# A change to a kernel

A Trainium2 kernel in raw Bass. Each change is traced through the code before it is run; then its result is given, and at the end why.

## The inputs

From the reference program:

~~~python
D_MODEL = 1024
BATCH = 1
SEQ = 512
DEPTH = 2
GRID_W = 64
CTX_LEN = 256
CHUNK = 128
A_HEADS = 4
A_HEAD_DIM = 128
A_W = A_HEADS * A_HEAD_DIM
B_GROUPS = 4
B_GROUP_DIM = 128
B_W = B_GROUPS * B_GROUP_DIM
AB_IN = 3 * A_W + 2 * B_W
AB_OUT = A_W + B_W
C_HEADS = 16
C_KV_HEADS = 4
C_GROUP = C_HEADS // C_KV_HEADS
C_HEAD_DIM = 64
C_Q_W = C_HEADS * C_HEAD_DIM
C_KV_W = C_KV_HEADS * C_HEAD_DIM
C_IN = 2 * C_Q_W + 2 * C_KV_W
WINDOW = 128
Q_BLOCK = 128
ROPE_BASE = 10000.0
NORM_EPS = 1e-6
NEG_INF = -1e30
N_EVEN = (DEPTH + 1) // 2
N_ODD = DEPTH // 2
DEPTH_2 = 1
N_META = 16
SSD_HEAD_DIM = 64
SSD_INNER = D_MODEL
SSD_HEADS = SSD_INNER // SSD_HEAD_DIM
SSD_GROUPS = 2
SSD_STATE = 128
SSD_CONV = 4
SB_HEAD_DIM = 64
SB_WIDTH = D_MODEL
SB_HEADS = SB_WIDTH // SB_HEAD_DIM
MIX_WIDTH = SSD_INNER + SB_WIDTH
D_FF = 256 * ((8 * D_MODEL // 3 + 255) // 256)
FFN_CONV = 3
EPS = 1e-6
XBC_WIDTH = SSD_INNER + 2 * SSD_GROUPS * SSD_STATE
OFF_Z = 0
OFF_XBC = OFF_Z + SSD_INNER
def setup_inputs(seed=0):
    out = dict(first_inputs(seed))
    for name, value in second_inputs(seed + 1).items():
        if name != "x":
            out[name + "_2"] = value
    return out
def setup_inputs(seed=0):
    import zlib
    import numpy as np
    out = dict(_drawn_inputs(seed))
    spreads = {}
    factors = {'ctx': 2.9,
     'norm_g': 5.743,
     'v_norm_g': 8.0,
     'spatial_b': 8.0,
     'sink_logit': 8.0,
     'ssd_conv_b_2': 6.845,
     'ffn_conv_b_2': 8.0}
    for name, (base, spread) in spreads.items():
        noise = np.random.default_rng([zlib.crc32(name.encode()), seed]).standard_normal(out[name].shape)
        drawn = base * np.exp(spread * noise) if base else spread * noise
        out[name] = __import__('jax').numpy.asarray(drawn.astype(out[name].dtype))
    for name, factor in factors.items():
        out[name] = (out[name] * factor).astype(out[name].dtype)
    return out
~~~

## The kernel

This version passes the check below. Parts that the changes do not touch are left out, as marked.

~~~python
from contextlib import ExitStack
import numpy as np
import concourse.bass as bass
from concourse import mybir
ALU = mybir.AluOpType
ACT = mybir.ActivationFunctionType
AX = mybir.AxisListType
F32 = mybir.dt.float32
F32R = mybir.dt.float32r
P = 128
D = 1024
KC = D // P
S = 512
CTX = 256
META = 16
SX = S + CTX
T2 = META + S
PAD = P - META
TP = PAD + T2
NT = TP // P
# ... lines 21 to 78 left out
def shape_constants():
# ... lines 80 to 84 left out
    before = np.where(r[None, :] < r[:, None], 0.0, NEG)
# ... lines 86 to 100 left out
    first, n = {}, 0
    for name, v in parts.items():
        first[name] = n
        n += v.shape[1]
    return np.ascontiguousarray(np.concatenate(list(parts.values()), 1).astype(np.float32)), first
CONST_FIRST = shape_constants()[1]
def two_blocks(nc, x, c, ctx, c_ctx, norm_g, ada_w, ada_b, w_in_ab, v_norm_g, spatial_w, spatial_b,
               w_out_ab, w_in_c, sink_logit, w_out_c, final_g, meta_tokens_2, mix_pre_g_2, w_in_2,
# ... lines 109 to 112 left out
    with stack:
# ... lines 114 to 133 left out
        before = sb("before", [P, P])
# ... lines 135 to 196 left out
        xn_hi, xn_lo, zs, xbc = plan(("xn_hi", [P, KC, T2], F32R), ("xn_lo", [P, KC, T2], F32R),
                                     ("zs", [P, KC, TP]), ("xbc", [P, XC + 1, TP]))
        ys_hi, ys_lo = plan(("ys_hi", [P, KC, T2], F32R), ("ys_lo", [P, KC, T2], F32R),
                            start=stage0 + 2 * size([P, KC, T2]) + size([P, KC, TP]))
        mixer = stage0 + 4 * size([P, KC, T2]) + size([P, KC, TP])
        assert size([P, XC + 1, TP]) <= 2 * size([P, KC, T2])
# ... lines 203 to 217 left out
        v_sb, sb_relu, sb_neg, sb_sum, sb_wT = plan(
            ("v_sb", [P, 2, NT, P]), ("sb_relu", [P, SB_BUFS, T2]), ("sb_neg", [P, SB_BUFS, T2]),
            ("sb_sum", [P, SB_BUFS, T2]), ("sb_wT", [P, SB_BUFS, NT, P]), start=mixer)
        q_odd, = plan(("q_odd", [P, 2, T2]), start=mixer + sum(
            size(shape) for shape in ([P, 2, NT, P], [P, SB_BUFS, T2], [P, SB_BUFS, T2], [P, SB_BUFS, T2], [P, SB_BUFS, NT, P])))
# ... lines 223 to 237 left out
        gemm_ps = [bank(0, 2), bank(2, 2)]
# ... lines 239 to 241 left out
        names = """vec_in x_in consts_in small_in dft_in vec_turned cols_ready cond_zeros cond_ready cond_wide group_ready x_turned ctx_ready x_ready
            vec2_in ada_rows rows_taken rows_turned ada1_in ada_acc hot_ready ada_summed ada_taken ada_sums mod_ready mod1_ready gate1_ready fill_ready raw0 raw1 split_half split slab_done evac0 evac1 slab_taken
# ... lines 244 to 248 left out
            chunk_e seg_ready seg_e ssd_operands ssd_y ssd_state ssd_used
            z_evac seg_sub z_silu gated gated_sq ysb_sq ysb_last mix_sums mix_scales mix_sqrt mix_rows mix_a mix_b post_scales sb_evac sb_vt sb_v sb_scores sb_in sb_l sb_d sb_wr sb_wt sb_wc sb_o sb_y
# ... lines 251 to 271 left out
        def two(ap):
            return ap.rearrange("p (h n) -> p h n", h=2)
# ... lines 274 to 281 left out
        NORMS = {
            "l0": (0, TILES_XC, 0, sq0, hp0), "l1": (1, TILES_XC, 0, sq1, hp1),
            "sbn": (None, TILES_2, PAD, sq2, hp2),
            "post": (2, TILES_2, PAD, sq2, hp2), "ffn": (3, TILES_2, PAD, sq3, hp3),
            "fin": (4, TILES_2, PAD, sq4, hp4)}
# ... lines 287 to 297 left out
        PRE_ROWS = pair_ps[0][:, PAD:TP]
# ... lines 299 to 318 left out
        SBU = [(0, 0)] + [(par, blk) for blk in range(1, NT) for par in range(2)]
# ... lines 320 to 328 left out
        def sb_out(u):
            m, v = divmod(u, len(SBU))
            return NT * m + (v + 1) // 2
# ... lines 332 to 336 left out
        def sb_norm(i):
            if isinstance(i, int) and i == 0:
                return {6: 0, 15: 1}
            if isinstance(i, int):
                return {}
            return {3: 0, 9: 1, 15: 2}
        def sb_norm_chunk(i, j):
            return j if isinstance(i, int) else 3 * i + (j - 1)
        def gated_rows(k):
            return zs[:, k, PAD:TP]
        MIX_PS = {5: 1, 6: 0, 7: 2, 0: 1, 1: 0, 2: 1, 3: 0, 4: 1}
        def mix_ps(k):
            return (gemm_ps + pair_ps[1:])[MIX_PS[k]]
# ... lines 350 to 371 left out
        def sb_live(i, u):
            return u < SBN and not (u < 0 and isinstance(i, int) and i == 0)
        def sb_wait(eng, what, per, i, n):
            if not isinstance(i, int) or per * i + n > 0:
# ... lines 376 to 382 left out
        def _(sp):
# ... lines 384 to 422 left out
            def stream(name, src, begin=0, end=None, beside=None):
                u = 2 if SLABS[name] % 2 == 0 else 1
                g0 = SLAB0[name]
                def load(i, j):
                    if not (isinstance(i, int) and g0 + j + u * i < 2):
                        sp.wait_ge(s["split"], g0 + j - 1 + u * i)
                    sp.dma_start(raw[:, (g0 + j) % 2, :, :], src(i, j)).then_inc(s_raw[(g0 + j) % 2], 16)
                def step(i):
                    for j in range(u):
                        load(i, j)
                    if beside:
                        beside(i)
                end = SLABS[name] // u if end is None else end
                if end - begin == 1:
                    step(begin)
                    return
                with sp.Fori(begin, end) as i:
                    step(i)
            def plain(w, c0):
                return lambda i, j: cols_of(w)[:, :, bass.ds(i * 2 * P + (j * P + c0), P)]
            def ada_beside(layer, c0, it0, ring, dma_sems):
                w = ada_w[layer].rearrange("(h k p) n -> p h k n", p=P, k=KH)
                def load(i):
                    for h in range(ADA_RING):
                        sp.wait_ge(s["ada_acc"], ADA_RING * it0 + h + 1 + ADA_RING * i)
                        sp.dma_start(ring[:, h, :, :], w[:, h, :, bass.ds(i * ADA_W + c0, ADA_W)])\
                          .then_inc(dma_sems[h], 16)
                return load
            stream("uv", plain(w_in_ab, 0), 0, 1)
            sp.wait_ge(s["mod_ready"], 1)
            stream("uv", plain(w_in_ab, 0), 1, 3, ada_beside(0, 2 * D - ADA_W, -1, ada_ring, s_ada_in))
            stream("uv", plain(w_in_ab, 0), 3, 4, ada_beside(1, -3 * ADA_W, -1, ada_ring, s_ada_in))
            stream("ga", plain(w_in_ab, 1024), beside=ada_beside(1, ADA_W, 3, ada_ring, s_ada_in))
            stream("xb", plain(w_in_ab, 1536), beside=ada_beside(1, 3 * ADA_W, 5, ada_ring, s_ada_in))
            stream("gb", plain(w_in_ab, 2048))
            sp.wait_ge(s["ada_summed"], 1)
            f = CONST_FIRST["dft_ch"]
            sp.dma_start(dft_ch[:, :], consts[:, f:f + 2 * P]).then_inc(s["dft_in"], 16)
            f = CONST_FIRST["dft_seq"]
            sp.dma_start(dft_seq[:, :, :, :].rearrange("p a b n -> p (a b n)"),
                         consts[:, f:f + 2 * S * S // P]).then_inc(s["dft_in"], 16)
            sp.wait_ge(s["ada_sums"], 1)
# ... lines 465 to 476 stand in the diff
            stream("kv", plain(w_in_c, 1024))
            stream("gc", plain(w_in_c, 1536))
            stream("wo_c", plain(w_out_c, 0))
            stream("dt", lambda i, j: cols_of(w_in_2)[:, :, OFF_DT:OFF_DT + P])
            stream("xbc", plain(w_in_2, OFF_XBC))
            stream("z", plain(w_in_2, 0))
            g0 = SLAB0["sb"]
            with sp.Fori(0, 4) as i:
                for j in range(6):
                    sp.wait_ge(s["split"], g0 + j - 1 + 6 * i)
                    c0 = (OFF_Q, OFF_K, OFF_V)[j % 3] + (j // 3) * P
                    sp.dma_start(raw[:, (g0 + j) % 2, :, :], cols_of(w_in_2)[:, :, bass.ds(i * 2 * P + c0, P)])\
                      .then_inc(s_raw[(g0 + j) % 2], 16)
            wo2 = w_out_2.rearrange("(h k p) n -> p h k n", h=2, p=P)
            g0 = SLAB0["wo_2"]
            for j, (h, k) in enumerate(MIX_SLABS):
                sp.wait_ge(s["split"], g0 + j - 1)
                sp.dma_start(raw[:, (g0 + j) % 2, :, :], wo2[:, h, :, k * P:(k + 1) * P])\
                  .then_inc(s_raw[(g0 + j) % 2], 16)
            g0 = SLAB0["up"]
            with sp.Fori(0, FC) as i:
                for h in range(2):
                    sp.wait_ge(s["split"], g0 + h - 1 + 2 * i)
                    sp.dma_start(raw[:, (g0 + h) % 2, :, :], cols_of(w_up_2)[:, :, bass.ds(i * P + h * FF, P)])\
# ... lines 501 to 503 left out
            with sp.Fori(0, KC // 2) as i:
                for j in range(2 * len(DOWN)):
                    k0, n = DOWN[j % len(DOWN)]
                    sp.wait_ge(s["split"], g0 + j - 1 + 2 * len(DOWN) * i)
                    sp.dma_start(raw[:, (g0 + j) % 2, 0:n, :],
                                 wd[:, k0:k0 + n, bass.ds(i * 2 * P + j // len(DOWN) * P, P)])\
# ... lines 510 to 515 left out
        def _(pool):
# ... lines 517 to 529 left out
            def slab(i, j, before_it):
                pool.wait_ge(s_raw[j], 16 * i + 16)
                if before_it:
                    pool.wait_ge(s["slab_done"], 2 * i + j - 1)
                split(j)
            def slab_pairs(begin, end):
                with pool.Fori(begin, end) as i:
# ... lines 537 to 551 left out
            for r, copy in ((at_or_after, masks[:, 0, :]), (at_or_before, masks[:, 1, :]), (ident, ident_r[:, :])):
                staged(nc.gpsimd.tensor_scalar(copy, r[:, :], 1.0, 0.0, ALU.mult, ALU.add))
# ... lines 554 to 572 left out
            def gate(k):
                staged(nc.gpsimd.tensor_tensor(gated_rows(k), gated_rows(k), xbc[:, k, PAD:TP], ALU.mult))
# ... lines 575 to 584 left out
            def ysb_square(m):
                pool.wait_ge(s["sb_y"], NT * (m + 1) + 1)
                gather_square(m, ysb[:, m, :], mix_sq[:, 1, :], s["ysb_sq"])
            for g in range(-2, 24):
                slab((g0 + 3 + g) // 2, (g0 + 3 + g) % 2, True)
                if g == 0:
                    pool.wait_ge(s["ssd_used"], NT + 1)
# ... lines 592 to 605 left out
        def _(act):
# ... lines 607 to 626 left out
            def block_squares(name, i, parts, gemm_name=None):
                k0, _, _, sq, _ = NORMS[name]
                for j in range(2):
# ... lines 630 to 634 left out
                    for src, c0, n in parts(bass.ds(2 * i + j, 1)):
                        ins = nc.scalar.activation(sq[:, j:j + 1, c0:c0 + n], src, ACT.Square)
                    ins.then_inc(s["sq"], 1)
            def stream_squares(name, gemm_name, parts):
                with act.Fori(0, KC // 2) as i:
                    block_squares(name, i, parts, gemm_name)
                norm_std(name)
            def norm_hi(name):
                _, _, _, _, hp = NORMS[name]
                hi, _, c = OPERAND[name]
                for k in range(KC):
                    act.wait_ge(s["hp"], HP0[name] + k + 1)
                    for _, c0, n, _, shift in norm_sources(name, k):
                        if shift is None:
                            ins = nc.scalar.copy(hi[:, c + k, c0:c0 + n], hp[:, k % 3, c0:c0 + n])
# ... lines 650 to 653 left out
            def evacuate(name, dst, src, func, squares=None, late=0):
                n, b0 = SLABS[name] // PER[name], BLOCK0[name]
                u = 2 if n % 2 == 0 else 1
                if n == 1:
                    act.wait_ge(s["slab_done"], block_done(name, 1))
                    nc.scalar.activation(dst(0), src(gemm_ps[b0 % 2]), func).then_inc(s_evac[b0 % 2], 1)
                    return
                with act.Fori(0, n // u) as i:
                    for j in range(u):
                        act.wait_ge(s["slab_done"], block_done(name, j + 1) + (late if j == 0 else 0) + u * PER[name] * i)
                        nc.scalar.activation(dst(i * u + j), src(gemm_ps[(b0 + j) % 2]), func)\
# ... lines 665 to 676 left out
            act.sem_inc(s["z_evac"], 1)
# ... lines 678 to 683 left out
            nc.scalar.copy(cond_w[:, :, 0:2], cond[:, :, :]).then_inc(s["cond_wide"], 1)
            def take_rows(j):
                act.wait_ge(s["ada_rows"], j + 1)
                nc.scalar.copy(m_rows[:, j * 4 * P:(j + 1) * 4 * P], ada_rows_at(j)).then_inc(s["rows_taken"], 1)
            nc.scalar.preload_act_table_set("sqrt_and_others")
            take_rows(0)
            for k in range(0, KC, 2):
                act.wait_ge(s["x_turned"], KC + k // 2 + 1)
                nc.scalar.copy(ctxT[:, k:k + 2, :].rearrange("p k n -> p (k n)"), bank(k // 2 % 4))\
# ... lines 693 to 702 left out
            def zdst(b0):
                return lambda b: zT[:, bass.ds(b + b0, 1), :]
# ... lines 705 to 711 left out
            for g in range(4):
# ... lines 713 to 715 left out
                nc.scalar.copy(pq[:, :, :], ps[:, 4 * 512:7 * 512].rearrange("p (t n) -> p t n", t=SX // P))\
# ... lines 717 to 720 left out
            for k in range(KC):
                if k == 0:
                    act.wait_ge(s["slab_done"], SLAB0["wo_ab"])
# ... lines 724 to 727 left out
                nc.scalar.copy(op_hi[:, k, :], y0_chunk(k)).then_inc(s["op_hi"], 1)
# ... lines 729 to 732 left out
            evacuate("q", lambda b: q_t[:, bass.ds(b, 1), :], narrow, ACT.Copy)
            evacuate("kv", lambda b: kv_t[:, bass.ds(b, 1), :], wide, ACT.Copy)
            evacuate("gc", lambda b: g_t[:, bass.ds(b, 1), :], narrow, ACT.Silu)
            def sink_column(par, head):
                nc.scalar.copy(att_scores(par, 0)[:, 0:1], sink_raw[:, head:head + 1]).then_inc(s["sink_col"], 1)
# ... lines 738 to 751 left out
            def copy_turned(u):
                act.wait_ge(s["att_out"], NS + u + 1 - PT_BUFS)
                act.wait_ge(s["p_turned"], u + 1)
                nc.scalar.copy(pT[:, u % PT_BUFS, 0:S], bank(0)).then_inc(s["p_copied"], 1)
            def gated_hi(k):
                act.wait_ge(s["att_gate"], PER_PAIR * (k + 1))
                nc.scalar.copy(op_hi[:, k, 0:S], g_t[:, k, :]).then_inc(s["op_hi"], 1)
# ... lines 759 to 786 left out
            nc.scalar.copy(xn_hi[:, :, 0:META], meta_n[:, :, :]).then_inc(s["meta_hi"], 1)
            for k in range(KC):
                act.wait_ge(s["hp"], HP0["pre"] + k + 1)
                nc.scalar.copy(xn_hi[:, k, META:T2], hp2[:, k % 3, META:T2]).then_inc(s["op_hi"], 1)
            def halves(ps_):
                return seg2(ps_)
            def conv_silu(b, j):
                act.wait_ge(s["conv_in"], b + 1)
                nc.scalar.activation(xbc[:, bass.ds(b, 1), PAD:TP], conv[:, j:j + 1, :], ACT.Silu)\
                  .then_inc(s["conv_done"], 1)
            g0, b0 = SLAB0["xbc"], BLOCK0["xbc"]
            def xbc_pair(i, silu):
                for j in range(2):
                    act.wait_ge(s["slab_done"], g0 + j + 1 + 2 * i)
                    nc.scalar.copy(two(xbc[:, bass.ds(2 * i + j, 1), PAD:TP].rearrange("p a n -> p (a n)")),
                                   halves(gemm_ps[(b0 + j) % 2])).then_inc(s_evac[(b0 + j) % 2], 1)
                    if silu:
                        conv_silu(2 * i + j - 2, j)
            evacuate("dt", lambda b: two(xbc[:, XC, PAD:TP]), halves, ACT.Copy)
            nc.scalar.preload_act_table_set("natural_log_exp_and_others")
            act.wait_ge(s["small_in"], SMALL)
            steps(nc.scalar.activation(neg_a[:, :], a_log[:, :], ACT.Exp))
            act.wait_ge(s["dt_e"], 1)
            steps(nc.scalar.activation(dtm[0:16, 2, :], dtm[0:16, 1, :], ACT.Exp))
            steps.wait()
            nc.scalar.activation(dtm[0:16, 1, :], dtm[0:16, 2, :], ACT.Ln, bias=1.0).then_inc(s["dt_l"], 1)
            nc.scalar.preload_act_table_set("silu_and_others")
            xbc_pair(0, False)
            with act.Fori(1, XC // 2) as i:
                xbc_pair(i, True)
# ... lines 817 to 826 stand in the diff
                if kind == 0:
                    for half in range(2):
                        h = slice(HEAD * half, HEAD * half + HEAD)
                        ins = nc.scalar.activation(two(qs[m][h, half, :]), seg2(gemm_ps[0][h, :]), ACT.Copy,
                                                   scale=ATT_SCALE)
                else:
                    ins = nc.scalar.copy(two((ks, vs)[kind - 1][:, m, :]), seg2(gemm_ps[0]))
                ins.then_inc(s["sb_evac"], 1)
            def clear_other(m):
                for half in range(2):
                    h = slice(HEAD * (1 - half), HEAD * (2 - half))
                    nc.scalar.copy(qs[m][h, half, :], zeros[h, 0:1].to_broadcast([HEAD, T2]))
            def chunk_in(i, j):
                act.wait_ge(s["ssd_used"], max(j, 1) + 2 * i)
                back = bass.ds(i * 2 * P + j * P, P)
                nc.scalar.copy(xst[j % 2][:, :, :], xbc[:, 0:XC, back]).then_inc(s["chunk_in"], 1)
                nc.scalar.copy(dt_t[0:16, :], xbc[0:16, XC, back]).then_inc(s["chunk_in"], 1)
            def chunk(i, j, more):
                for g in range(2):
                    act.wait_ge(s["chunk_acs"], 2 * j + g + 1 + 4 * i)
                    nc.scalar.activation(cexp[:, 8 * g:8 * g + 8, :].rearrange("p h l -> p (h l)"), bank(2, 2),
                                         ACT.Exp).then_inc(s["chunk_e"], 1)
# ... lines 849 to 855 stand in the diff
                    take(0, 0, g0 + 1)
                act.wait_ge(s["dec_in"], j + 1 + 2 * i)
                nc.scalar.activation(dec[:, :], acs[:, :], ACT.Exp).then_inc(s["dec_ready"], 1)
                for g in range(2):
# ... lines 860 to 876 stand in the diff
            act.wait_ge(s["ssd_used"], NT + 1)
            clear_other(1)
            def sb_logs(i, u):
                m, par, blk, nq, q0, nk, buf = sb_unit(u)
                neg = sb_neg[0:nq, buf, 0:nk]
                act.wait_ge(s["sb_in"], SBN * i + u + 1)
                nc.scalar.activation(neg, neg, ACT.Exp).then_inc(s["sb_l"], 1)
                act.wait_ge(s["sb_l"], 2 * SBN * i + 2 * u + 1)
                nc.scalar.activation(neg, neg, ACT.Ln, bias=1.0).then_inc(s["sb_l"], 1)
            def sb_iteration(i, last):
                for u in range(sb_steps(last)):
                    if sb_live(i, u - 2):
                        m, par, blk, nq, q0, nk, buf = sb_unit(u - 2)
                        w_ps, a = sb_bank(u - 2), sb_tile(u - 2, 1)
                        sb_wait(act, "sb_o", 2 * NT, i, sb_out(u - 2 - SB_BUFS) + 1)
                        act.wait_ge(s["sb_wt"], SBN * i + u - 1)
                        ins = nc.scalar.copy(sb_wT[0:META, buf, 0, 0:nq], w_ps[0:META, 0:nq])
                        if blk:
                            ins = nc.scalar.copy(sb_wT[:, buf, 1:1 + blk, :].rearrange("p a n -> p (a n)"),
# ... lines 896 to 901 left out
                    if u in sb_norm(i):
# ... lines 903 to 905 left out
                        nc.scalar.activation(ys_hi[:, bass.ds(sb_norm_chunk(i, j), 1), :],
                                             zs[:, bass.ds(sb_norm_chunk(i, j), 1), PAD:TP], ACT.Identity,
                                             scale=cols[:, 0, bass.ds(sb_norm_chunk(i, j) + COL["ssd_norm"], 1)])\
# ... lines 909 to 914 left out
                    if u in SB_TAKE and (u <= len(SBU) or not last):
                        m, kind, g = SB_TAKE[u]
                        take(m, kind, g0 + 3 + g + 1 + 6 * i)
# ... lines 918 to 920 left out
            def take_mix(k, src):
                nc.scalar.copy(two(mixT[:, k, :]), halves(src)).then_inc(s["mix_a"], 1)
            def take_early(k):
                act.wait_ge(s["slab_done"], g0m + k + 1)
# ... lines 925 to 927 left out
                take_mix(k, gemm_ps[0])
            sb_logs(0, 0)
            sb_iteration(0, False)
            with act.Fori(1, SB_PAIRS // 2 - 1) as i:
# ... lines 932 to 934 left out
            act.wait_ge(s["sb_y"], SB_PAIRS * NT + 1)
# ... lines 936 to 941 left out
            for n, k in enumerate(MIX_ORDER):
                if k >= MIX_EARLY:
                    act.wait_ge(s["slab_done"], g0m + KC + n + 1)
# ... lines 945 to 951 left out
            nc.scalar.activation(stat[:, 0:NT], mix_n[:, 30:35], ACT.Sqrt).then_inc(s["std"], 1)
# ... lines 953 to 959 left out
            with act.Fori(0, FC) as i:
# ... lines 961 to 963 left out
                nc.scalar.copy(f_hi[:, bass.ds(i, 1), :], fgl[:, :].unsqueeze(1)).then_inc(s["ffn_hi"], 1)
            evacuate("down", lambda b: two(fT[:, bass.ds(b, 1), :].rearrange("p a n -> p (a n)")), halves,
                     ACT.Copy, ("fin", fT))
            for t in range(1, S // P, 2):
                act.wait_ge(s["out_turned"], t + 1)
                nc.scalar.copy(y_out[:, t, :], (gemm_ps + pair_ps)[t][:, :]).then_inc(s["out_ready_act"], 1)
        @block.vector
        def _(dve):
# ... lines 972 to 987 left out
            def stream_adds(name):
                clear_sum(name)
                with dve.Fori(0, KC // 2) as i:
# ... lines 991 to 1067 left out
            with dve.Fori(0, ADA_B0) as i:
                steps.begin(i, 2 * KC)
                for h in range(ADA_RING):
                    dve.wait_ge(s_ada_in[h], 16 + 16 * i)
                    ada_products(h, ada_ring[:, h, :, :], lambda c_: ada_acc[:, bass.ds(i, 1), c_, :].rearrange("p a n -> p (a n)"))
# ... lines 1073 to 1097 left out
            def fourier_gate(g):
                dve.wait_ge(s["seq_dft"], g + 1)
                f_ps = gemm_ps[g % 2]
# ... lines 1101 to 1129 left out
            def add_gated(name, layer, with_ctx, norm):
                b0 = BLOCK0[name]
                clear_sum(norm)
                def blocks(i, adds):
                    for j in range(2):
                        dve.wait_ge(s["slab_done"], block_done(name, j + 1) + 2 * i)
                        o = gemm_ps[(b0 + j) % 2]
                        gate = mod[:, bass.ds(2 * i + (24 * layer + 2 * KC + j), 1), :]
                        x_k = xT[:, bass.ds(2 * i + j, 1), META:T2]
                        ins = nc.vector.scalar_tensor_tensor(x_k, o[:, 0:S].unsqueeze(1), gate[:, 0, 0:1], x_k,
                                                             ALU.mult, ALU.add)
                        if with_ctx:
                            c_k = ctxT[:, bass.ds(2 * i + j, 1), :]
# ... lines 1143 to 1149 left out
                with dve.Fori(1, KC // 2) as i:
# ... lines 1151 to 1165 left out
            with dve.Fori(0, KC) as i:
                steps.begin(i, 5)
                q_k = q_t[:, bass.ds(i, 1), :]
# ... lines 1169 to 1257 left out
            for k in range(KC):
                b = BLOCK0["wo_c"] + k
                dve.wait_ge(s["slab_done"], block_done("wo_c", k + 1))
                nc.vector.scalar_tensor_tensor(lat(k), gemm_ps[b % 2][:, 0:S], mod[:, 24 + 2 * KC + k, 0:1], lat(k),
# ... lines 1262 to 1304 left out
            steps(nc.vector.memset(xbc[:, :, 0:PAD], 0.0))
            steps(nc.vector.memset(prev[:, :], 0.0))
            all_evacuated(dve, "dt")
            dtr = xbc[0:16, XC, PAD:TP]
# ... lines 1309 to 1321 left out
            with dve.Fori(0, XC // 2) as i:
                steps.begin(i, 2 * (taps - 1))
                for j in range(2):
                    xk = xbc[:, bass.ds(2 * i + j, 1), :]
                    def w_col(k):
                        return cols[:, 1, bass.ds(2 * i + (j + XC * k), 1)]
                    dve.wait_ge(s_evac[(b0 + j) % 2], 2 + (b0 + j) // 2 + i)
                    dve.wait_ge(s["conv_done"], 2 * i + j + 1)
                    steps(nc.vector.tensor_scalar(conv[:, j:j + 1, :], xk[:, :, PAD:TP], w_col(taps - 1),
                                                  cols[:, 1, bass.ds(2 * i + (j + VEC_B["conv_b"]), 1)],
                                                  ALU.mult, ALU.add))
                    for k in range(1, taps):
                        steps.wait()
                        o = conv[:, j:j + 1, k:T2]
                        ins = nc.vector.scalar_tensor_tensor(o, xk[:, :, PAD:TP - k], w_col(taps - 1 - k), o,
# ... lines 1337 to 1344 left out
            dve.sem_inc(s["ssd_used"], 1)
# ... lines 1346 to 1359 left out
            def chunk(i, j, more):
# ... lines 1361 to 1394 left out
                if more:
                    chunk_start(i, j + 1)
                dve.wait_ge(s["ssd_y"], j + 1 + 2 * i)
                ins = nc.vector.tensor_tensor(xbc[:, 0:KC, bass.ds(i * 2 * P + j * P, P)], xst_t[:, 0:KC, :],
                                              pair_ps[0][:, :].rearrange("p (k l) -> p k l", k=KC), ALU.add)
                if not more:
                    ins.then_inc(s["ssd_used"], 1)
# ... lines 1402 to 1407 left out
                nc.vector.tensor_tensor(prev[:, :], prev[:, :], pair_ps[1][:, :], ALU.add).then_inc(s["ssd_used"], 1)
            chunk_start(0, 0)
            with dve.Fori(0, NT // 2) as i:
                steps.begin(i, 2 * 14)
                for j in range(2):
                    chunk(i, j, True)
                steps.end(NT // 2)
            chunk(NT // 2, 0, False)
            dve.wait_ge(s["ssd_used"], NT + 1)
# ... lines 1417 to 1428 left out
            def sb_iteration(i, last):
                for u in range(sb_steps(last)):
                    if u - 1 in sb_norm(i):
                        j = sb_norm(i)[u - 1]
                        if not isinstance(i, int) or j:
# ... lines 1434 to 1437 left out
                        nc.vector.scalar_tensor_tensor(ys_lo[:, bass.ds(sb_norm_chunk(i, j), 1), :],
                                                       zs[:, bass.ds(sb_norm_chunk(i, j), 1), PAD:TP],
                                                       cols[:, 0, bass.ds(sb_norm_chunk(i, j) + COL["ssd_norm"], 1)],
                                                       ys_hi[:, bass.ds(sb_norm_chunk(i, j), 1), :].bitcast(F32),
                                                       ALU.mult, ALU.subtract)\
                          .then_inc(s["op_ready"], 1)
                    if sb_live(i, u - SB_SKEW) and sb_outputs(u - SB_SKEW):
# ... lines 1445 to 1447 left out
                        dve.wait_ge(s["sb_o"], 2 * NT * i + h + 1)
                        o = sb_bank(u - SB_SKEW)[:, 0:n].unsqueeze(1)
                        nc.vector.tensor_copy(ysb[:, bass.ds(2 * i + m, 1), q0:q0 + n], o).then_inc(s["sb_y"], 1)
# ... lines 1451 to 1461 left out
                    if u % len(SBU) == 1 and u < SBN:
                        m = u // len(SBU)
                        dve.wait_ge(s["sb_vt"], 2 * i + m + 1)
                        steps(nc.vector.tensor_copy(v_sb[0:META, m, 0, :], gemm_ps[0][0:META, 0:P]))
                        steps(nc.vector.tensor_copy(v_sb[:, m, 1:NT, :].rearrange("p t n -> p (t n)"),
                                                    gemm_ps[0][:, P:NT * P]))
# ... lines 1468 to 1473 left out
            with dve.Fori(1, SB_PAIRS // 2 - 1) as i:
# ... lines 1475 to 1487 left out
            dve.wait_ge(s["slab_done"], SLAB0["wo_2"])
# ... lines 1489 to 1511 left out
            for n, k in enumerate(MIX_ORDER):
                if k < MIX_EARLY:
                    dve.wait_ge(s["slab_done"], SLAB0["wo_2"] + KC + n + 1)
                    nc.vector.tensor_tensor(two(mixT[:, k, :]), two(mixT[:, k, :]), seg2(mix_ps(k)), ALU.add)\
# ... lines 1516 to 1518 left out
            nc.vector.scalar_tensor_tensor(mix_n[:, 30:35], pair_ps[1][:, 0:NT], 1.0 / D, mix_n[:, 15:20],
# ... lines 1520 to 1527 left out
            with dve.Fori(0, FC) as i:
                steps.begin(i, 4)
                def w_col(k):
                    return cols[:, 2, bass.ds(i + FC * k, 1)]
                dve.wait_ge(s["slab_done"], g0 + 1 + 2 * i)
                steps.wait()
                nc.vector.tensor_tensor(two(gp[:, 2:2 + T2]), seg2(gemm_ps[b0 % 2]), two(rstd_ffn[:, :]), ALU.mult)\
                  .then_inc(s_evac[b0 % 2], 1)
                dve.wait_ge(s_evac[b0 % 2], 2 + b0 // 2 + i)
                steps(nc.vector.tensor_scalar(gacc[:, :], gp[:, 2:2 + T2], w_col(2),
                                              cols[:, 1, bass.ds(i + VEC_B["ffn_b"], 1)], ALU.mult, ALU.add))
# ... lines 1539 to 1547 left out
                dve.wait_ge(s["slab_done"], g0 + 2 + 2 * i)
                nc.vector.tensor_tensor(two(fgl[:, :]), seg2(gemm_ps[(b0 + 1) % 2]), two(gacc[:, :]), ALU.mult)\
# ... lines 1550 to 1553 left out
                steps(nc.vector.tensor_tensor(f_lo[:, bass.ds(i, 1), :], fgl[:, :].unsqueeze(1),
                                              f_hi[:, bass.ds(i, 1), :].bitcast(F32), ALU.subtract))
# ... lines 1556 to 1561 left out
            for t in range(0, S // P, 2):
                dve.wait_ge(s["out_turned"], t + 1)
                nc.vector.tensor_copy(y_out[:, t, :], (gemm_ps + pair_ps)[t][:, :]).then_inc(s["out_ready"], 1)
        @block.tensor
        def _(pe):
# ... lines 1567 to 1584 left out
            def products(o, hi, lo, w_h, w_l, kn, k0, segs, first, last, slab_end=True, ready=None, rest=None):
                for k in range(kn):
# ... lines 1587 to 1590 left out
                    a, z = first and k == 0, last and k == kn - 1
# ... lines 1592 to 1597 left out
                if slab_end:
                    ins.then_inc(s["slab_done"], 1)
            def gemm(name, hi, lo, segs, ready=None, cuts=((0, KC),), beside=None):
# ... lines 1601 to 1603 left out
                def body(i, ready=None):
                    for jb in range(u):
                        b = b0 + jb
                        pe.wait_ge(s_evac[b % 2], 1 + b // 2 + (i if u == 2 else 0))
                        for h, (k0, kn) in enumerate(cuts):
# ... lines 1609 to 1611 left out
                            products(gemm_ps[b % 2], hi, lo, w_hi[:, slot, :, :], w_lo[:, slot, :, :], kn, k0, segs,
# ... lines 1613 to 1617 left out
                if n > u:
                    with pe.Fori(1, n // u) as i:
# ... lines 1620 to 1713 left out
            for g in range(4):
# ... lines 1715 to 1736 left out
                o = gemm_ps[g % 2]
# ... lines 1738 to 1813 left out
            def values(st, part):
# ... lines 1815 to 1821 left out
                elif att_lasts(2 * st + 2):
# ... lines 1823 to 1851 left out
            ins.then_inc(s["pre_sums"], 1)
            pe.wait_ge(s["pre_scales"], 2)
            for t, (c0, n) in enumerate(TILES_2):
                ins = mm(PRE_ROWS[:, c0:c0 + n], pre_r[0:n, 4 + t:5 + t].to_broadcast([n, P]), ident[0:n, 0:n],
                         start=True, stop=True)
            ins.then_inc(s["pre_rows"], 1)
            for t, (c0, n) in enumerate(TILES_X):
                ins = mm(FINAL_ROWS[:, c0:c0 + n], pre_r[:, t:t + 1].to_broadcast([P, P]), ident[:, :],
                         start=True, stop=True)
            ins.then_inc(s["final_rows"], 1)
            gemm("dt", xn_hi, xn_lo, SEG_2, ready=OP_DONE["y1"])
            gemm("xbc", xn_hi, xn_lo, SEG_2)
            all_evacuated(pe, "xbc")
            def slab_chunk(slot, k):
                products(gemm_ps[0], xn_hi, xn_lo, w_hi[:, slot, k:k + 1, :], w_lo[:, slot, k:k + 1, :], 1, k,
                         SEG_2, k == 0, k == KC - 1, k == KC - 1)
            g0z = SLAB0["z"]
            def z_chunks(t, j, k0, k1):
                for k in range(k0, k1):
                    if k == 0:
# ... lines 1872 to 1886 stand in the diff
                for k in range(KC):
                    nc.tensor.transpose(bank(2, 2)[:, k * P:(k + 1) * P], xst[j % 2][:, k, :], ident[:, :])
                for g in range(2):
                    nc.tensor.transpose(pair_ps[1][:, g * P:(g + 1) * P], xst[j % 2][:, KC + g, :], ident[:, :])
                nc.tensor.transpose(pair_ps[1][:, 2 * P:2 * P + H], dt_t[0:H, :], ident[0:H, 0:H])\
                    .then_inc(s["chunk_turned"], 1)
            def chunk(i, j, more):
                xst_t, xdt_t, t = xst[j % 2], xdt[j % 2], 2 * i + j
                pe.wait_ge(s["chunk_scaled"], j + 1 + 2 * i)
                for g in range(2):
                    if g:
                        pe.wait_ge(s["seg_sub"], 2 * j + 1 + 4 * i)
                    for h in range(8):
                        ins = mm(bank(2, 2)[:, h * P:(h + 1) * P], adt[:, 8 * g + h:8 * g + h + 1].to_broadcast([P, P]),
                                 tri[:, :], start=True, stop=True)
                    ins.then_inc(s["chunk_acs"], 1)
                    if g == 0:
                        pe.wait_ge(s["ssd_used"], j + 1 + 2 * i)
                        mm(pair_ps[1][:, S:S + H], tri[:, :], adt[:, :], start=True, stop=True)
                        mm(pair_ps[1][:, S + H:S + 2 * H], ones[:, :], adt[:, :], start=True, stop=True)
                        for c in range(2):
                            ins = mm(pair_ps[1][:, S + P + c * P:S + 2 * P + c * P], xst_t[:, KC + c, :],
# ... lines 1909 to 1921 stand in the diff
                for h in range(H):
                    o = pair_ps[0][HEAD * (h % 2):HEAD * (h % 2) + HEAD, (h // 2) * P:(h // 2 + 1) * P]
                    mm(o, xdt_t[:, h * HEAD:(h + 1) * HEAD], seg[:, h, :], start=True, stop=False)
                    ins = mm(o, prev[:, h * HEAD:(h + 1) * HEAD], cexp[:, h, :], start=False, stop=True)
                ins.then_inc(s["ssd_y"], 1)
                if not more:
                    return
                pe.wait_ge(s["chunk_b"], j + 2 + 2 * i)
                for g in range(2):
                    ins = mm(pair_ps[1][:, g * S:(g + 1) * S], b_tok[:, j % 2, g * P:(g + 1) * P],
                             xdd[:, g * S:(g + 1) * S], start=True, stop=True)
                ins.then_inc(s["ssd_state"], 1)
            chunk_turn(0, 0)
            with pe.Fori(0, NT // 2) as i:
                for j in range(2):
                    chunk(i, j, True)
            chunk(NT // 2, 0, False)
            g0 = SLAB0["sb"]
            def sb_chunk(i, g, k):
                if k == 0:
                    pe.wait_ge(s["split"], g0 + 3 + g + 1 + 6 * i)
                    if g % 3:
                        pe.wait_ge(s["sb_evac"], 3 + g + 6 * i)
# ... lines 1945 to 1951 stand in the diff
                pe.wait_ge(s["sb_evac"], 3 * m + 2 + 6 * i)
                held = [w + u // SBN * SBN for w in SB_HELD[u % SBN]]
                outputs = [w for w in held if sb_outputs(w)]
                turned = [w for w in held if not sb_outputs(w)]
                if outputs:
                    sb_wait(pe, "sb_y", 2 * NT, i, sb_out(outputs[-1]) + 2)
                if turned:
                    sb_wait(pe, "sb_wc", SBN, i, turned[-1] + 1)
                z_ps = sb_bank(u)
                if blk == 0:
                    pe.sem_inc(s["pe_gate"], 1)
                    for half in range(2):
                        ins = mm(z_ps[32 * half:32 * half + 32, 0:META], qs[m % 2][:, half, 0:32],
                                 ks[:, m % 2, 0:META], start=True, stop=True)
                else:
                    q_u = qs[m % 2][:, par, q0:q0 + nq]
                    if SB_BANKS[u % SBN][1] == 1:
                        ins = mm(z_ps[:, 0:nk], q_u, ks[:, m % 2, 0:nk], start=True, stop=True)
                    else:
                        mm(z_ps[:, S - META:S], q_u, ks[:, m % 2, 0:META], start=True, stop=True)
                        ins = mm(z_ps[:, S:S + blk * P], q_u, ks[:, m % 2, META:nk], start=True, stop=True)
                ins.then_inc(s["sb_scores"], 1)
            g0m = SLAB0["wo_2"]
            def mix_products(n, k0, k1):
                h, k = MIX_SLABS[n]
                o = gemm_ps[0] if n < MIX_EARLY else mix_ps(k)
                if k0 == 0:
                    pe.wait_ge(s["split"], g0m + n + 1)
                hi, lo = ((ys_hi, ys_lo), (xn_hi, xn_lo))[h]
                slot = (g0m + n) % 2
                products(o, hi, lo, w_hi[:, slot, k0:k1, :], w_lo[:, slot, k0:k1, :], k1 - k0, k0, SEG_2,
                         k0 == 0 and (h == 0 or k < MIX_EARLY), k1 == KC and (h == 1 or k < MIX_EARLY), k1 == KC,
                         ready=OP_DONE["ssd"] if n == KC else None)
            def mix_early(c, n):
                for c in range(c, c + n):
                    if c == 0:
                        pe.wait_ge(s["sb_v"], SB_PAIRS)
                        pe.wait_ge(s["op_ready"], OP_DONE["ssd"])
                    elif c % KC == 0:
# ... lines 1991 to 1999 stand in the diff
                        if j < chunks:
                            sb_chunk(i, chunk // KC, chunk % KC)
                            chunk += 1
                        if j == 0 and sb_scored(u + 1, last):
                            sb_scores(i, u + 1)
                    if tail:
                        mix_early(early, MIX_STEP // 2)
                    if u % len(SBU) == 1 and u < SBN:
                        m = u // len(SBU)
                        pe.wait_ge(s["sb_evac"], 3 * m + 3 + 6 * i)
                        for t in range(NT):
                            n, c0 = (META, 0) if t == 0 else (P, META + (t - 1) * P)
                            ins = nc.tensor.transpose(gemm_ps[0][0:n, t * P:(t + 1) * P], vs[:, m, c0:c0 + n],
                                                      ident[:, :])
                        ins.then_inc(s["sb_vt"], 1)
                    if sb_live(i, u - 1):
                        m, par, blk, nq, q0, nk, buf = sb_unit(u - 1)
                        o = sb_bank(u - 1)
                        pe.wait_ge(s["sb_wr"], SBN * i + u)
# ... lines 2019 to 2051 left out
            with pe.Fori(1, SB_PAIRS // 2 - 1) as i:
                sb_iteration(i, False)
            sb_iteration(SB_PAIRS // 2 - 1, True)
            pe.wait_ge(s["sb_y"], SB_PAIRS * NT + 1)
# ... lines 2056 to 2061 left out
            mm(sums[:, 0:2 * NT], zeros[:, :], zeros[:, 0:2 * NT], start=True, stop=True)
# ... lines 2063 to 2065 left out
            mix_sum(NT, mix_sq[:, 1, :])
            pe.wait_ge(s["ysb_last"], 1)
            mix_sum(NT, sq2[:, 0, :]).then_inc(s["mix_sums"], 1)
# ... lines 2069 to 2089 left out
            for first in range(0, S // P, 2):
                for k in range(KC):
                    pe.wait_ge(s["norm_done"], 16 + (k + 1 if first == 0 else KC))
                    for t in range(first, first + 2):
                        ins = nc.tensor.transpose((gemm_ps + pair_ps)[t][:, k * P:(k + 1) * P],
# ... lines 2095 to 2097 left out
INPUTS = ["x", "c", "ctx", "c_ctx", "norm_g", "ada_w", "ada_b", "w_in_ab", "v_norm_g", "spatial_w", "spatial_b",
          "w_out_ab", "w_in_c", "sink_logit", "w_out_c", "final_g", "meta_tokens_2", "mix_pre_g_2", "w_in_2",
# ... lines 2100 to 2112 left out
def build(nc, inputs):
    arrays, args = {}, []
    for name in INPUTS:
# ... lines 2116 to 2118 left out
        elif name not in ("ada_w", "meta_tokens_2"):
# ... lines 2120 to 2127 left out
~~~

## The check

Each version is built for the chip and then run in the instruction-level simulator with its race detector on. The run must end, and the outputs must be finite and agree with the reference within bounds. A version can fail by a data race, a semaphore race, a deadlock, NaN or inf, wrong values, a read of memory that it has not written, or a refusal by the build. The simulator fills memory that was never written with NaN and refuses most reads of bytes that still belong to an earlier tile.

## Change 1, to the kernel above

~~~diff
--- before.py
+++ after.py
@@ -465,12 +465,12 @@
             sp.dma_start(sw[:, :, :], spatial_w.rearrange("h q p -> q h p")).then_inc(s["small_in"], 16)
             sp.dma_start(s_bias[:, :, :], spatial_b.partition_broadcast(P)).then_inc(s["small_in"], 16)
             stream("wo_ab", plain(w_out_ab, 0))
-            stream("q", plain(w_in_c, 0), 0, 1)
+            stream("q", plain(w_in_c, 0), 0, 2)
             sp.wait_ge(s["op_ready"], OP_DONE["l1"])
             w_gate = ada_w[1].rearrange("(h k p) n -> p h k n", p=P, k=KH)
             for h in range(ADA_RING):
                 sp.dma_start(ada_ring1[:, h, :, :], w_gate[:, h, :, 3 * D - ADA_W:3 * D]).then_inc(s["ada1_in"], 16)
-            stream("q", plain(w_in_c, 0), 1)
+            stream("q", plain(w_in_c, 0), 2)
             for name, dst in (("cos", cos), ("sin", sin)):
                 f = CONST_FIRST[name]
                 sp.dma_start(dst[:, :], consts[:, f:f + S]).then_inc(s["consts_in"], 16)
@@ -817,10 +817,9 @@
             for j in range(2):
                 conv_silu(XC - 2 + j, j)
             g0z = SLAB0["z"]
-            def take_z(t, j):
-                act.wait_ge(s["slab_done"], g0z + j + 1 + 2 * t)
-                nc.scalar.copy(two(zs[:, bass.ds(2 * t + j, 1), PAD:TP].rearrange("p a n -> p (a n)")),
-                               halves(gemm_ps[0])).then_inc(s["z_evac"], 1)
+            def take_z(n):
+                act.wait_ge(s["slab_done"], g0z + n + 1)
+                nc.scalar.copy(two(zs[:, n, PAD:TP]), halves(gemm_ps[0])).then_inc(s["z_evac"], 1)
             g0 = SLAB0["sb"]
             def take(m, kind, done):
                 act.wait_ge(s["slab_done"], done)
@@ -849,7 +848,7 @@
                     if g == 0 and more:
                         chunk_in(i, j + 1)
                 if more:
-                    take_z(2 * i + j, 0)
+                    take_z(2 * (2 * i + j) + 1)
                 else:
                     act.wait_ge(s["ssd_used"], NT)
                     clear_other(0)
@@ -860,17 +859,16 @@
                     act.wait_ge(s["seg_ready"], 2 * j + g + 1 + 4 * i)
                     nc.scalar.activation(seg[:, 8 * g:8 * g + 8, :], seg[:, 8 * g:8 * g + 8, :], ACT.Exp)\
                       .then_inc(s["seg_e"], 1)
-                if more:
-                    take_z(2 * i + j, 1)
-                else:
+                if more and 2 * i + j < NT - 2:
+                    take_z(2 * (2 * i + j) + 2)
+                elif not more:
                     take(0, 1, g0 + 2)
             act.wait_ge(s["dt_ready"], 1)
             chunk_in(0, 0)
             nc.scalar.preload_act_table_set("natural_log_exp_and_others")
-            with act.Fori(0, NT // 2) as i:
-                for j in range(2):
-                    chunk(i, j, True)
-            chunk(NT // 2, 0, False)
+            take_z(0)
+            for t in range(NT):
+                chunk(t // 2, t % 2, t < NT - 1)
             act.wait_ge(s["z_evac"], KC + 1)
             nc.scalar.activation(zs[:, :, PAD:TP], zs[:, :, PAD:TP], ACT.Silu).then_inc(s["z_silu"], 1)
             nc.scalar.preload_act_table_set("natural_log_exp_and_others")
@@ -1872,15 +1870,13 @@
                         pe.wait_ge(s["split"], g0z + j + 1 + 2 * t)
                         pe.wait_ge(s["z_evac"], j + 1 + 2 * t)
                     slab_chunk((g0z + j) % 2, k)
+            z_chunks(0, 0, 0, KC)
             H = 16
             def first_chunks(g, k0, k1):
                 for k in range(k0, k1):
                     if k == 0:
                         pe.wait_ge(s["split"], SLAB0["sb"] + 3 + g + 1)
-                        if g > -3:
-                            pe.wait_ge(s["sb_evac"], 3 + g)
-                        else:
-                            pe.wait_ge(s["z_evac"], KC + 1)
+                        pe.wait_ge(s["sb_evac"], 3 + g)
                     slab_chunk((SLAB0["sb"] + 3 + g) % 2, k)
             def chunk_turn(i, j):
                 pe.wait_ge(s["chunk_in"], 2 * j + 2 + 4 * i)
@@ -1909,13 +1905,13 @@
                                      xst_t[:, KC + 2 + c, :], start=True, stop=True)
                         ins.then_inc(s["chunk_sums"], 1)
                     if more:
-                        z_chunks(t, 0, 4 * g, 4 * g + 4)
+                        z_chunks(t, 1, 4 * g, 4 * g + 4)
                     else:
-                        first_chunks(-3, 4 * g, 4 * g + 4)
+                        first_chunks(-2, 4 * g, 4 * g + 4)
                 if not more:
-                    first_chunks(-2, 0, KC)
+                    first_chunks(-1, 0, KC)
                 else:
-                    z_chunks(t, 1, 0, KC)
+                    z_chunks(t, 2, 0, KC)
                     pe.wait_ge(s["seg_sub"], 2 * j + 2 + 4 * i)
                     chunk_turn(i, j + 1)
                 pe.wait_ge(s["ssd_operands"], j + 1 + 2 * i)
@@ -1945,7 +1941,6 @@
                     else:
                         pe.wait_ge(s["sb_v"], 1 + g // 3 + 2 * i)
                 slab_chunk((g0 + 3 + g) % 2, k)
-            first_chunks(-1, 0, KC // 2)
             pe.wait_ge(s["ssd_used"], NT + 1)
             def sb_scores(i, u):
                 m, par, blk, nq, q0, nk, buf = sb_unit(u)
@@ -1991,9 +1986,12 @@
                         pe.wait_ge(s["mix_a"], c // KC)
                     mix_products(c // KC, c % KC, c % KC + 1)
             def sb_iteration(i, last):
-                chunk = -4
+                first = isinstance(i, int) and i == 0
+                chunk = 0 if first else -4
                 for u in range(sb_steps(last)):
                     chunks = SB_CHUNKS.get(u, 0) if u <= len(SBU) or not last else 0
+                    if first and u == 0:
+                        chunks = 0
                     tail = last and u in MIX_TAIL
                     early = (u - MIX_TAIL[0]) * MIX_STEP
                     for j in range(max(chunks, 1)):
~~~

### Trace

1. Hunks in order.
   - SP: `stream("q", ..., 0, 2)` then `2`. This moves q slabs 2 and 3 ahead of the `op_ready` wait. It touches `raw` and `split`.
   - ACT: `take_z(n)` takes one integer index and waits `slab_done` g0z+n+1. It writes `zs[:, n]` from `gemm_ps[0]` and raises `z_evac`.
   - ACT `chunk`: the first take is now z slab 2t+1, and the second is 2t+2 only for t < NT-2.
   - ACT loop: `take_z(0)` first, then five unrolled chunks.
   - PE: `z_chunks(0, 0, 0, KC)` before the chunks. `first_chunks` always waits on `sb_evac`.
   - PE `chunk`: `z_chunks(t, 1, ...)` and `z_chunks(t, 2, ...)`. In the last chunk, g=-2 replaces -3 inside the g loop and -1 replaces -2 after it.
   - PE: the half slab `first_chunks(-1, 0, KC // 2)` is removed.
   - PE `sb_iteration`: the first iteration starts at chunk 0 and runs no slab chunks at u=0.

2. Sizes: T2 = 528, TP = 112+528 = 640, NT = 5, KC = 8. z has eight slabs. Chunks t = 0..3 run with `more`, and t = 4 is `chunk(2, 0, False)`.

3. SP, stream q. Can SP now block before `op_ready`?
   - Slab q2 waits `split` >= g0+1 and q3 waits g0+2, so q0 and q1 must have been split.
   - The Pool `slab` asks `slab_done` >= index-1. For q1 that is g0, the end of wo_ab, which precedes the l1 norm and needs no q product.
   - The ring loads for `ada_ring1` still follow the same `op_ready` wait.
   - Whatever Pool does between those slabs is left out. On the printed lines there is no cycle here.
   - The two loops cover 0..1 and 2..3, four pairs and eight slabs. The `raw` waits keep their form, two slabs behind.

4. z slabs, start. `act.sem_inc(s["z_evac"], 1)` gives 1.
   - PE slab 0 waits `z_evac` >= 1, which passes. All of slab 0 goes into `gemm_ps[0]`, after `all_evacuated(pe, "xbc")`. ACT `take_z(0)` waits g0z+1 and raises `z_evac` to 2.
   - `take_z(0)` sits after `chunk_in(0, 0)`, whose `ssd_used` >= 1 comes from the DVE `sem_inc`. Neither depends on the PE chunk loop.

5. t=0. PE g=0 sends its acs products, and then `z_chunks(0, 1, 0, 4)` waits `z_evac` >= 2, met by `take_z(0)`.
   - g=1 waits `seg_sub` >= 1, sends acs and finishes slab 1, so `slab_done` is g0z+2.
   - ACT has passed both `chunk_acs` waits by then, and `take_z(1)` raises `z_evac` to 3.
   - PE `z_chunks(0, 2, 0, KC)` waits 3. After `seg_e`, ACT `take_z(2)` waits g0z+3, which that slab gives.
   - The take waited on inside the g loop, `take_z(0)`, came from before this chunk. That matters for step 8.

6. Middle trip t=2: inside the g loop PE waits `z_evac` >= 6, given by `take_z(4)` in chunk 1's second half. After the loop it waits 7, given by `take_z(5)` in this chunk's first half, whose `slab_done` g0z+6 is already reached. This works.

7. t=3: slab 7 waits `z_evac` >= 8, given by `take_z(6)` at t=2. ACT then does `take_z(7)`, giving 9. `z_chunks(3, 2, 0, KC)` is slab g0z+8, the first sb slab if sb follows z, and it waits `z_evac` >= 9. ACT takes nothing after it, because 2i+j = 3 is not below NT-2 = 3. So this result stays in `gemm_ps[0]` until chunk 4's `take(0, 0, g0 + 1)`. The z index range 0..7 is complete.

8. t=4 on PE, g=0. It sends eight acs products and raises `chunk_acs` to 4*2+1 = 9. It waits `ssd_used` >= 5, then sends the sums.
   - Next comes `first_chunks(-2, 0, 4)`. At k=0 it executes `pe.wait_ge(s["sb_evac"], 3 + g)`, that is `sb_evac` >= 1. The g=1 acs products come after it in PE program order.
   - Who raises `sb_evac` to 1? The raise is `ins.then_inc(s["sb_evac"], 1)` in ACT `take`. The first `take` is `take(0, 0, g0 + 1)` in chunk 4.

9. t=4 on ACT. The chunk begins `for g in range(2): act.wait_ge(s["chunk_acs"], 2 * j + g + 1 + 4 * i)`, so 9 and then 10. `if more: ... else:` stands one indentation level outside that loop. `clear_other(0)` and `take(0, 0, ...)` therefore come only after the wait for 10.
   - `chunk_acs` reaches 10 only through PE's g=1 products, which stand behind the `sb_evac` >= 1 wait. PE waits for ACT and ACT waits for PE.

10. Could `sb_evac` start at 1, like `z_evac`? Slab index 3+g waits exactly 3+g in `sb_chunk`, so its previous slabs must all be taken. `sb_scores` waits 3m+2+6i, which is 2 for the q and k takes. `sb_vt` waits 3 for all three takes. These thresholds count takes from zero, whereas the z waits are index+1 over the initial 1. An initial 1 would let slab -2 overwrite `gemm_ps[0]` before slab -3 was taken, even in the old order. No printed line raises it early.

11. Did the old order have this cycle? There the g loop held `first_chunks(-3, ...)`, waiting `z_evac` >= 9, given by chunk 3. The `sb_evac` wait came after both acs groups. The shift by one slab moved a wait on a same-chunk take between the two acs groups.

12. Can anything else free either queue? ACT executes strictly in order, and the PE reorder window pulls only LDWEIGHTS ahead, so the g=1 matmuls cannot pass the blocked wait (the Trainium skill's TensorE page keeps MATMULs in program order). DVE and Pool have no printed raise of `chunk_acs` or `sb_evac`.

13. Remaining places, briefly. `first_chunks(-1)` would wait `sb_evac` >= 2, from `take(0, 1, g0 + 2)` in ACT's second half, which is consistent after the g loop. In `sb_iteration`, starting at 0 matches three completed slabs if `SB_CHUNKS` at 0 was four chunks; its table is left out. The integer `zs[:, n, PAD:TP]` gives [P, 528] for `two`, a legal operand. Bank use before chunk 4 is ordered by `z_evac`, and `bank(2, 2)` is apart from `gemm_ps[0]`.

14. Weighing: the z accounting holds through chunk 3, and no earlier race shows in the printed lines. In chunk 4 the cycle between PE (`sb_evac` >= 1) and ACT (`chunk_acs` >= 10) is met on every schedule. The forecast is a deadlock in the last SSD chunk.

Verdict before the run: it deadlocks (chance of passing: 3 in 100).

### Result

The version deadlocked.

~~~text
DeadlockException: Deadlock detected!
simulate(): machine quiescent with 56 timeline(s) still parked — deadlock:
  core 0 I-1042: parked on SemWait { wait: SyncWait { sync_type: semaphore, id: 132, ant_name: Some("s_slab_done"), wait_mode: sem_ge_imm, wait_value: Some(79), wait_reg: None }, receive_overhead_ns: 8 }
  core 0 I-10645: parked on SemWait { wait: SyncWait { sync_type: semaphore, id: 219, ant_name: Some("s_sb_evac"), wait_mode: sem_ge_imm, wait_value: Some(1), wait_reg: None }, receive_overhead_ns: 29 }
~~~

## Trying a fix

Steps 8 and 9 found it: I-10645 is PE's `s_sb_evac` >= 1 inside the last chunk's g=0 pass. I-1042's `s_slab_done` >= 79 is likely Pool, waiting behind it. Slab -2 must follow both `chunk_acs` groups; moving it on PE leaves ACT's write order alone.

~~~diff
--- before.py
+++ after.py
@@ -1907,6 +1907,6 @@
                     if more:
                         z_chunks(t, 1, 4 * g, 4 * g + 4)
-                    else:
-                        first_chunks(-2, 4 * g, 4 * g + 4)
+                    elif g:
+                        first_chunks(-2, 0, KC)
                 if not more:
                     first_chunks(-1, 0, KC)
~~~

PE now raises `chunk_acs` to 10 before slab -2 waits for `sb_evac` >= 1, so ACT reaches `take(0, 0, g0 + 1)`. Slab -1 then waits for 2, which ACT's second half gives without needing `ssd_y`. All three slabs still end before `sb_iteration`. The risk that remains is the left-out `SB_CHUNKS`: it must hold four chunks at u=0. An early z write over a shared region is a smaller risk. Chance of passing: 80 in 100.

The patched version passed the check.

The run confirms that the wait cycle is gone. The patch cures it by giving up the filler of slab -2 between the two `chunk_acs` groups of the last chunk; the rest of the change stays. The try's "must follow both `chunk_acs` groups" is too strong: ScalarE could instead take slab -3 in its g=0 pass, after its `ssd_used` wait. Its Pool reading, its "without needing `ssd_y`" and its `SB_CHUNKS` remark rest partly on left-out lines. The patched version was not run on a chip.

## Why change 1 failed

The rule comes from the code's waits plus in-order queues: an increment that TensorE awaits between two products must not stand, on ScalarE, behind a wait for the second product. The Trainium skill's TensorE page makes ScalarE strict FIFO and keeps MATMULs in program order. Before the change, the slab between the groups waited, apart from its `split`, for no take later than the previous chunk's. A chip would hang too (not run).

The trace in hindsight. The forecast before the change was run was right. Steps 8 and 9 decided it, and their counts hold on recount. Step 10 is false in one place: "Slab index 3+g waits exactly 3+g in `sb_chunk`". There, only g not divisible by 3 waits for `sb_evac`; otherwise the wait is `sb_v` >= `1 + g // 3 + 2 * i`. The wait for 3+g at every g is the one in `first_chunks`, so the finding stands. The message settles step 10's doubt about an early increment: `sb_evac` never reached 1. Step 13 rested on the left-out `SB_CHUNKS` table, and step 3 partly on left-out Pool lines. The patched version keeps both arrangements and passes.

To carry over. When software-pipelined slab work is moved forward by one slot, recheck each wait that now falls between two handshakes of a loop: the increment it needs must come from the partner engine before that engine's wait for the second handshake.
